# A change to a kernel

A Trainium2 kernel in raw Bass. Each change is traced through the code before it is run; then its result is given, and at the end why.

## The inputs

From the reference program:

~~~python
D_MODEL = 1024
BATCH = 1
SEQ = 256
DEPTH = 2
CTX_LEN = 256
GRID_W = 64
HEAD_DIM = 64
A_Q_HEADS = 6
A_KV_HEADS = 2
F_GROUPS = 4
F_GROUP_CH = 64
C_Q_HEADS = 6
C_KV_HEADS = 2
WINDOW = 128
Q_BLOCK = 128
ROPE_THETA = 10000.0
AXIS_ROT = HEAD_DIM // 2
D_FF = -(-8 * D_MODEL // (3 * 256)) * 256
NORM_EPS = 1e-6
NEG_INF = -1e30
Q_A_W = A_Q_HEADS * HEAD_DIM
KV_A_W = A_KV_HEADS * HEAD_DIM
F_W = F_GROUPS * F_GROUP_CH
Q_C_W = C_Q_HEADS * HEAD_DIM
KV_C_W = C_KV_HEADS * HEAD_DIM
IN_WIDTH = Q_A_W + 2 * KV_A_W + F_W + Q_C_W + 2 * KV_C_W
MIX_WIDTH = Q_A_W + F_W + Q_C_W
RMS_EPS = 1e-6
N_BRANCH = 3
A_HEADS = 6
A_WIDTH = A_HEADS * HEAD_DIM
A_BLOCK = 256
A_TOPK = 3
A_QCHUNK = 32
B_HEADS = 6
B_WIDTH = B_HEADS * HEAD_DIM
B_KV_DIM = HEAD_DIM
B_TOPK = 256
B_IDX_HEADS = 4
B_IDX_DIM = HEAD_DIM
B_QCHUNK = 128
C_GROUPS = ((128, 1), (512, 4), (2048, 16))
C_SLOTS = 4
C_HEADS = C_SLOTS * len(C_GROUPS)
C_WIDTH = C_SLOTS * HEAD_DIM
C_BLOCK = 128
def setup_inputs(seed=0):
    out = dict(first_inputs(seed))
    for name, value in second_inputs(seed + 1).items():
        if name != "x":
            out[name + "_2"] = value
    return out
def setup_inputs(seed=0):
    import zlib
    import numpy as np
    out = dict(_drawn_inputs(seed))
    spreads = {}
    factors = {'b_ada': 2.869,
     'g_mix': 3.531,
     'q_norm': 8.0,
     'k_norm': 8.0,
     'sink': 8.0,
     'norm_g_2': 3.952,
     'final_norm_g_2': 2.824}
    for name, (base, spread) in spreads.items():
        noise = np.random.default_rng([zlib.crc32(name.encode()), seed]).standard_normal(out[name].shape)
        drawn = base * np.exp(spread * noise) if base else spread * noise
        out[name] = jnp.asarray(drawn.astype(out[name].dtype))
    for name, factor in factors.items():
        out[name] = (out[name] * factor).astype(out[name].dtype)
    return out
~~~

## The kernel

This version passes the check below. Parts that the changes do not touch are left out, as marked.

~~~python
from contextlib import ExitStack
import numpy as np
import concourse.bass as bass
from concourse import mybir
ALU = mybir.AluOpType
ACT = mybir.ActivationFunctionType
AX = mybir.AxisListType
F32 = mybir.dt.float32
F32R = mybir.dt.float32r
P = 128
D = 1024
KC = D // P
HD = 64
SEQ = 256
NT = SEQ // P
DEPTH = 2
# ... lines 17 to 25 left out
UNIT = 2048
RING = 3
SPLIT = 2
# ... lines 29 to 32 left out
    def next(self, sem, k=1):
        self.n[id(sem)] = self.n.get(id(sem), 0) + k
        return self.n[id(sem)]
    def now(self, sem):
        return self.n.get(id(sem), 0)
FIRST_BLOCKS = [
    dict(pieces=[(0, 512)], kind="qk", norm=True, chunk=0),
    dict(pieces=[(896, 1408)], kind="qk", norm=False, chunk=4),
    dict(pieces=[(512, 896), (1408, 1536)], kind="v", off=0),
]
FV_A, FV_F, FV_C = 0, 128, 384
SECOND_BLOCKS = [
    dict(pieces=[(1792, 1984), (2432, 2752)], kind="qk", norm=False, chunk=8, dup=True),
    dict(pieces=[(768, 1152), (1984, 2048), (2752, 2756)], kind="v", off=0),
    dict(pieces=[(0, 512)], kind="qk", norm=False, chunk=0),
    dict(pieces=[(512, 768), (1536, 1792)], kind="qk", norm=False, chunk=4),
    dict(pieces=[(2756, 3268)], kind="qk", norm=False, chunk=13),
    dict(pieces=[(3268, 3780)], kind="qk", norm=False, chunk=17),
    dict(pieces=[(3780, 4292)], kind="qk", norm=False, chunk=21),
    dict(pieces=[(4292, 4676)], kind="v", off=452),
    dict(pieces=[(4676, 5060)], kind="v", off=836),
# ... lines 54 to 57 left out
MERGE_GATE = 5316
TURN_LAG = (3, 2)
# ... lines 60 to 66 stand in the diff
    return sum(b - a for a, b in pieces)
def proj_jobs(blocks, tiles, kv_tiles=()):
    out = []
    for b, blk in enumerate(blocks):
        w = width(blk["pieces"])
        for t in list(tiles) + list(kv_tiles):
            lo = 384 if t in kv_tiles and blk["kind"] == "qk" else 0
# ... lines 74 to 82 left out
def build_program(nc, a, consts, out):
    ctx = ExitStack()
    with ctx:
        sbuf_top = [SBUF_BASE]
        def sb(name, shape, dt=F32):
            size = 4 * int(np.prod(shape[1:]))
            t = nc.alloc_sbuf_tensor_at(name, shape, dt, offset=sbuf_top[0])
            where[name] = sbuf_top[0]
            sbuf_top[0] += -(-size // 32) * 32
            return t
        def within(name, of, at, shape, dt=F32):
            return nc.alloc_sbuf_tensor_at(name, shape, dt, offset=where[of] + at)
        def sem(name):
            return ctx.enter_context(nc.semaphore(name))
        where = {}
        resid = sb("resid", [P, 2 * NT, D])
        scr = sb("scr", [P, 2 * NT, D])
        hTh = sb("hTh", [P, KC, 4 * P], F32R)
        hTl = sb("hTl", [P, KC, 4 * P], F32R)
# ... lines 102 to 106 left out
        work = sb("work", [P, 5376])
        ident = sb("ident", [P, P])
        identr = sb("identr", [P, P], F32R)
        sel = sb("sel", [P, 2 + 2 * P])
        rope1 = sb("rope1", [P, NT, 128])
        dftC = sb("dftC", [P, 2, P])
        rope2 = sb("rope2", [P, NT, 128])
# ... lines 114 to 120 stand in the diff
        bcols = sb("bcols", [P, 96])
        mod = sb("mod", [P, DEPTH, 6, KC, 2])
        scl = sb("scl", [P, DEPTH, 2, KC, 2])
# ... lines 124 to 145 left out
        adar = within("adar", "scr", 8192, [P, 2, 512])
        mixv = within("mixv", "scr", 0, [P, 2, SEQ])
        ffh = within("ffh", "work", 0, [P, 2, 2, 512], F32R)
# ... lines 149 to 154 stand in the diff
        isc = work[:, 0:512].rearrange("p (t n) -> p t n", t=2)
        itmp = work[:, 512:768]
# ... lines 157 to 167 left out
        psum = ctx.enter_context(nc.psum_tensor("psum", [P, 8, 512], F32))
        ps = [psum[:, i, :] for i in range(8)]
        PJ, SC, TP = (0, 1, 2), (3, 4), (5, 6)
        TURN, OUT, BESIDE = (4, 5), 6, 7
        DOWN_LAST = (4, 5, 6, 7, 0, 1, 2, 3)
        WIDE = (4, 0, 1, 2, 3)
        def raw3(u, w):
            return raw[:, u % RING, 0:(UNIT // w) * w].rearrange("p (k w) -> p k w", w=w)
        def parts(n, w):
            return [x[:, n % SPLIT, 0:(UNIT // w) * w].rearrange("p (k w) -> p k w", w=w) for x in (wh, wl)]
        def norm_banks(step, l, stream):
            if stream == 1:
                return (5, 6, 7, 3) if step == "norm1" else (5, 6, 7, 4)
            if step == "norm1" and l == 1:
                return (4, 5, 6, 7)
            return (5, 6, 7, 2) if step == "norm1b" and l == 0 else (5, 6, 7, 3)
        def row_order(step, l):
            found = []
            for a_, b_ in [X, C] if step == "norm1" or (step == "norm1b" and l == 0) else [X]:
                if step == "norm1b" or (step, l) in (("norm2", 1), ("final", 1)):
                    found.append([(a_, 0), (b_, 0), (a_, 1), (a_, None), (b_, 1), (b_, None)])
                elif (step, l) == ("norm1", 1):
                    found.append([(a_, 0), (a_, 1), (b_, 0), (a_, None), (b_, 1), (b_, None)])
# ... lines 191 to 196 stand in the diff
        def n_four(l):
# ... lines 198 to 205 left out
        unit_loaded = [sem(f"unit_loaded{i}") for i in range(RING)]
# ... lines 207 to 210 left out
        setup_pe = sem("setup_pe")
        cols_ready = sem("cols_ready")
        csil_ready = sem("csil_ready")
# ... lines 214 to 216 left out
        ada_row = sem("ada_row")
# ... lines 218 to 223 stand in the diff
        xn_ready = sem("xn_ready")
        xnT_done = sem("xnT_done")
        hT_ready = sem("hT_ready")
# ... lines 227 to 234 left out
        half_used = sem("half_used")
        group_done = sem("group_done")
        evac_act = sem("evac_act")
        evac_dve = sem("evac_dve")
# ... lines 239 to 280 left out
        X, C = (0, 1), (2, 3)
# ... lines 282 to 287 left out
        def tiles_of(l):
            return X + C if l == 0 else X
        def jobs1(l):
            return proj_jobs(FIRST_BLOCKS, tiles_of(l), () if l == 0 else C)
        jobs2 = proj_jobs(SECOND_BLOCKS, X)
# ... lines 293 to 345 left out
        for step, l in program:
# ... lines 347 to 381 left out
        plan_count = Count()
        units = []
        barriers = []
        splits = []
        split_of = {}
# ... lines 387 to 389 left out
        def plan(loads, used, value, elements=UNIT):
            u = len(units)
            split_of[u] = len(splits)
            splits.append((u, elements, used, value))
            units.append((loads, (lo_ready, len(splits))))
        def wide_loads(w, pieces, u, hf):
            loads, at, wid = [], 0, width(pieces)
            for c0, c1 in pieces:
                loads.append((raw3(u, wid)[:, 0:4, at:at + c1 - c0], kview(w, 4 * hf, 4 * hf + 4, c0, c1)))
                at += c1 - c0
            return loads
        def plan_wide(w, pieces, n_groups):
            plan(wide_loads(w, pieces, len(units), 0), half_used, plan_count.next(half_used), 4 * width(pieces))
            plan(wide_loads(w, pieces, len(units), 1), group_done, plan_count.next(group_done, n_groups),
                 4 * width(pieces))
# ... lines 405 to 410 left out
        def plan_mixed(w, c0, c1, n_groups):
            plan(mixed_loads(w, c0, c1, len(units), 0), half_used, plan_count.next(half_used))
# ... lines 413 to 428 stand in the diff
                for hf in range(2):
# ... lines 430 to 465 left out
        barriers.append(len(splits))
# ... lines 467 to 469 left out
        @block.sync
# ... lines 471 to 484 stand in the diff
                    load(gates[0:2, 0, n, :], a["b_ada"][l, D * k:D * k + D].partition_broadcast(2), bias_loaded)
            def load_unit(u):
                loads, _ = units[u]
                if u >= RING:
                    sp.wait_ge(*units[u - RING][1])
                for dst, src in loads:
# ... lines 491 to 502 stand in the diff
            load(wmask[:, :, :], consts["wmask"])
# ... lines 504 to 544 left out
        def _(pe):
# ... lines 546 to 550 left out
            def bank(b):
                if b in freed:
                    pe.wait_ge(*freed.pop(b))
                return ps[b]
            def arrive(u):
                pe.wait_ge(*loaded(u))
            def have_parts(u):
                pe.wait_ge(lo_ready, split_of[u] + 1)
            def product(o, left, right, first, last):
                pe.matmul(o, left[0], right[0], start=first, stop=False)
# ... lines 561 to 568 stand in the diff
                o = bank(at)
                for k in range(KC):
                    if k % 4 == 0:
                        arrive(unit[0] + k // 4)
                    mm = pe.matmul(o[32 * (k % 4):32 * (k % 4) + 32, :], csil[:, k, :],
                                   raw3(unit[0] + k // 4, 512)[:, k % 4, :],
                                   start=(k < 4), stop=(k >= 4), skip_group_check=True)
                    if k % 4 == 3:
                        mm.then_inc(ada_half, 1)
                freed[at] = (ada_row, c.next(ada_row))
                unit[0] += 2
                ada_n[0] += 1
                return la, b, n, c.now(ada_row)
            def ada_spread(la, b, n, row_value, at=2):
                pe.wait_ge(ada_row, row_value)
                o = bank(at)
                if b // 2 in (2, 5):
                    pe.matmul(o[:, :], sel[:, 2:2 + P], adar[:, n % 2, :], start=True, stop=True)\
                        .then_inc(ada_spread_done, 1)
                else:
                    for x in range(4):
                        mm = pe.transpose(o[:, P * x:P * x + P], adar[:, n % 2, P * x:P * x + P], ident[:, :])
                    mm.then_inc(ada_spread_done, 1)
                freed[at] = (ada_kept, c.next(ada_kept))
            def ada_spread_ctx(n, at):
                o = bank(at)
                pe.matmul(o[:, :], sel[:, 2 + P:2 + 2 * P], adar[:, n % 2, :], start=True, stop=True)\
# ... lines 596 to 608 stand in the diff
                    yield
                    ada_spread(*made, BESIDE)
                    yield
# ... lines 612 to 638 stand in the diff
                o = bank(b)
                hi, lo = parts(split_of[u], 256)
                for f in halves:
                    for k in range(k0, k1):
                        mm = product(o[:, SEQ * f:SEQ * f + SEQ],
                                     (hi[:, k, P * f:P * f + P], lo[:, k, P * f:P * f + P]), rhs(k),
                                     k == k0, k == k1 - 1)
# ... lines 646 to 670 stand in the diff
                        mm.then_inc(group_done, 1)
                        freed[banks[n]] = (free, c.next(free))
                    if (hf, n) == (0, len(groups) - 1):
# ... lines 674 to 683 stand in the diff
                o = bank(b)
                for n in range(n_chunks):
                    mm = pe.transpose(o[:, P * n:P * n + P], source(n), ident[:, :])
# ... lines 687 to 692 stand in the diff
                def turn_roped(leave=0):
# ... lines 694 to 698 left out
                def between_halves(b):
                    turn_roped(len(ready) // 4 * 2)
                    if blocks is SECOND_BLOCKS and b - 1 in INDEX_AT:
# ... lines 702 to 712 stand in the diff
                            ready.append((n_roped[0], nq % 2, lo, 5 if blk.get("dup") else (hi - lo) // P))
# ... lines 714 to 785 left out
            def fourier_beside(l):
                for t0 in ((0, 2) if l == 0 else (0,)):
                    for cc in range(2):
# ... lines 789 to 792 left out
                        mm.then_inc(four_done, 1)
# ... lines 794 to 803 left out
            def wout(tiles, lhs, merged=False):
                pj[0] = 0
                for hf in range(2):
                    def left(n, t):
# ... lines 808 to 814 stand in the diff
                nt = len(tiles)
# ... lines 816 to 821 left out
                def gate_up(u, i, j):
                    for kind in range(2):
                        pe.wait_ge(lo_ready, split_of[u + kind] + 1 + 6 * j)
                        hi, lo = parts(split_of[u + kind], 256)
                        for f in range(2):
# ... lines 827 to 831 left out
                            for k in range(KC):
                                mm = product(ps[b][:, 0:n_col], (hi[:, k, P * f:P * f + P], lo[:, k, P * f:P * f + P]),
                                             (hTh[:, k, 0:n_col], hTl[:, k, 0:n_col]), k == 0, k == KC - 1)
                            mm.then_inc(gu_done, 1)
                def first_gate_up():
                    for s in range(nt // 2):
                        for kind in range(2):
                            have_parts(f0 + kind)
                            hi, lo = parts(split_of[f0 + kind], 256)
# ... lines 841 to 854 stand in the diff
                    hi, lo = parts(split_of[u], 1024)
                    for n, t in enumerate(tiles):
                        for hf in range(2):
# ... lines 858 to 861 left out
                            if i == 9 and x < 4:
                                pe.wait_ge(ysum_done, y0 + 16 * nt + 2 * nt - 4 + x + 1)
                            elif i == 9:
                                pe.wait_ge(*((silu_ready, s0 + 22) if b < 2 else (prod_done, p0 + 22)))
                            elif i < 9 and (x >= 4 or i > 0):
                                pe.wait_ge(ysum_done, y0 + 2 * nt * i + x - 3 + 4 * nt * j)
# ... lines 868 to 903 left out
            def gate_groups():
                have_parts(unit[0])
                narrow(unit[0], 0, KC, lambda k: (hTh[:, k, 0:SEQ], hTl[:, k, 0:SEQ]), evac_act)
# ... lines 907 to 924 stand in the diff
                        pe.wait_ge(masks_rounded, 1)
                    pe.wait_ge(tp_evac, c.now(tp_evac))
# ... lines 927 to 932 left out
                if step == "att2":
                    if l == 0:
                        pe.wait_ge(masks_rounded, 2)
                    pe.wait_ge(tp_evac, c.now(tp_evac))
                    attention(att[step, l], True, merge_gates(), ready2[0])
                if step == "wout1":
                    pe.wait_ge(mix_split, pairs_until("att1", l))
                    pe.wait_ge(mixT_ready, c.now(mixT_ready))
# ... lines 941 to 956 left out
        def _(act):
# ... lines 958 to 964 left out
            def norm_rows(s, step, l):
                for t, hf in row_order(step, l)[s]:
                    if hf is not None:
                        half = slice(512 * hf, 512 * hf + 512)
                        act.wait_ge(*rows_from[t][hf])
                        act.activation(scr[:, t, half], resid[:, t, half], ACT.Square, scale=D ** -0.5,
                                       accum_out=ss[:, t, hf:hf + 1]).then_inc(row_squares, 1)
                        continue
                    act.wait_ge(rstd_ready, c.next(rstd_ready))
                    for hf in range(2):
                        half = slice(512 * hf, 512 * hf + 512)
                        act.activation(scr[:, t, half], resid[:, t, half], ACT.Copy, scale=rstd[:, t:t + 1])\
                            .then_inc(xn_ready, 1)
            n_split, n_used, passed = [0], [0], [1]
            def split_ahead(ahead=SPLIT):
                while n_split[0] < min(n_used[0] + ahead, barriers[passed[0]]):
                    w = n_split[0]
                    u, m, _, _ = splits[w]
                    act.wait_ge(*loaded(u))
                    if w >= SPLIT:
                        act.wait_ge(*splits[w - SPLIT][2:])
                    act.activation(wh[:, w % SPLIT, 0:m], raw[:, u % RING, 0:m], ACT.Copy).then_inc(hi_ready, 1)
                    n_split[0] += 1
# ... lines 988 to 1108 left out
            def four_evacuated():
                act.wait_ge(four_done, c.next(four_done))
                act.activation(four[:, 0, :], ps[BESIDE], ACT.Copy).then_inc(four_evac, 1)
# ... lines 1112 to 1116 left out
            def four_led(n):
                t0, cc = n // 2 * 2, n % 2
# ... lines 1119 to 1134 stand in the diff
                            h, i = hTh[:, k, SEQ * s:SEQ * s + SEQ], o[:, SEQ * x:SEQ * x + SEQ]
                            if which == 2:
                                ins = act.activation(h, i, ACT.Copy, scale=cols[:, 48 + 8 * l + k:49 + 8 * l + k])
                            else:
# ... lines 1139 to 1144 stand in the diff
                act.activation(mmh[:, 2 * p:2 * p + 2, :], branch[:, p % 2, 2, :].rearrange("p (k n) -> p k n", k=2),
                               ACT.Copy).then_inc(merged_lead, 1)
            def ffn(l):
                nt = len(tiles_of(l))
                f0, g0, _ = ffn_first[l]
                a0 = c.now(actv_ready)
                def lead(u, j):
# ... lines 1152 to 1155 left out
                    act.wait_ge(s, v + (8 if s is gu_done else 4 * nt) * j)
                    act.activation(wh[:, w % SPLIT, :], raw[:, u % RING, :], ACT.Copy).then_inc(hi_ready, 1)
                def silu(i, j):
                    for f in range(2):
# ... lines 1160 to 1162 left out
                        act.activation(silg[:, f, 0:P * nt], ps[f][:, 0:P * nt], ACT.Silu).then_inc(silu_ready, 1)
# ... lines 1164 to 1234 left out
        def _(dve):
            c = Count()
            pj, scn = [0], [0]
            def link(ins):
                ins.then_inc(dve_chain, 1)
                dve.wait_ge(dve_chain, c.next(dve_chain))
            def own(ins, s):
                ins.then_inc(s, 1)
                dve.wait_ge(s, c.next(s))
            n_split, n_used, passed = [0], [0], [1]
            def split_ahead(ahead=SPLIT):
                while n_split[0] < min(n_used[0] + ahead, barriers[passed[0]]):
                    rest(splits[n_split[0]][0], 0)
                    n_split[0] += 1
            def rest(u, j):
                w = split_of[u]
                m = splits[w][1]
                dve.wait_ge(hi_ready, w + 1 + 6 * j)
# ... lines 1253 to 1260 stand in the diff
                dve.wait_ge(ada_half, c.next(ada_half, 2))
                if n >= 2:
                    dve.wait_ge(ada_spread_done, spread_at[n - 2])
                spread_at.append((spread_at[-1] if spread_at else 0) + (2 if la == 0 and b // 2 in (2, 5) else 1))
                o = ps[n % 2 if at is None else at]
                if b // 2 in (2, 5):
                    dve.wait_ge(bias_loaded, 32 * (la + 1))
                    own(dve.tensor_tensor(adar[:, n % 2, :], o, gates[:, 0, b // 6, 512 * (b % 2):512 * (b % 2) + 512],
                                          ALU.add), ada_row)
                else:
                    own(dve.tensor_copy(adar[:, n % 2, :], o), ada_row)
                ada_n[0] += 1
            def gate_keep(s, k, hf, at):
                dve.wait_ge(ada_spread_done, c.next(ada_spread_done))
                own(dve.tensor_copy(gates[:, s, k // 3, 512 * hf:512 * hf + 512], ps[at]), ada_kept)
            def ada_keep(la, b, at=2):
                k, hf = b // 2, b % 2
                if k in (2, 5):
                    gate_keep(0, k, hf, at)
                    return
                dve.wait_ge(ada_spread_done, c.next(ada_spread_done))
                link(dve.tensor_reduce(modp[:, :, :], ps[at].rearrange("p (n q j) -> p n j q", n=4, q=4)[:, :, 0:2, :],
                                       AX.X, ALU.add))
# ... lines 1284 to 1303 stand in the diff
                    yield
# ... lines 1305 to 1310 left out
            def norm(streams, which, l, step):
                def tail(s, kk, written):
                    dve.wait_ge(dve_chain, written)
                    at = slice(SEQ * s, SEQ * s + SEQ)
# ... lines 1315 to 1324 stand in the diff
                                waiting = None
# ... lines 1326 to 1336 left out
                            ins.then_inc(dve_chain, 1)
# ... lines 1338 to 1346 stand in the diff
                dve.wait_ge(sq_ready, c.next(sq_ready))
# ... lines 1348 to 1351 left out
            def proj(blocks, jobs, first, l):
                nq = 0
                n_normed = sum(blocks[b].get("norm", False) for b, _, _, _ in jobs)
                for b, t, lo, hi in jobs:
# ... lines 1356 to 1411 left out
                    for n, (s0, s1, dst, pat) in enumerate(segs):
                        def view(x):
                            return x.rearrange(pat["pattern"], v=2, g=3) if pat else x
                        if roped_in:
                            ins = dve.tensor_tensor(dst, view(rcos[:, s, s0:s1]), view(rsin[:, s0:s1]), ALU.add)
# ... lines 1417 to 1669 left out
            def final(n):
                for t in X:
                    for hf in range(2):
                        half = slice(512 * hf, 512 * hf + 512)
                        dve.wait_ge(xn_ready, c.next(xn_ready))
                        own(dve.tensor_tensor((resid if n == 0 else scr)[:, t, half], scr[:, t, half], grow[:, n, half],
# ... lines 1676 to 1682 stand in the diff
                    if l == 0:
# ... lines 1684 to 1730 left out
        def _(pool):
# ... lines 1732 to 1804 left out
            for step, l in program:
# ... lines 1806 to 1813 left out
                if step == "norm1b":
                    inv_sqrt(step, l)
                    rows[0] += 2 * len(tiles_of(l))
                    pool.wait_ge(hT_ready, rows[0])
                    pool.memset(scr[:, 0:len(tiles_of(l)), :], 0.0).then_inc(yzero, 1)
# ... lines 1819 to 1830 left out
                if step == "merge2":
                    for p in range(4):
                        pool.wait_ge(evac_dve, c.next(evac_dve, 3) - 1)
                        x, y = branch[:, p % 2, 0, :], branch[:, p % 2, 1, :]
# ... lines 1835 to 1841 stand in the diff
    p = np.arange(P)
    sel = np.zeros((P, 2 + 2 * P), f)
# ... lines 1844 to 1878 left out
def kernel(**inputs):
# ... lines 1880 to 1883 left out
    arrays, args, consts = {}, {}, {}
    for name in _INS:
        arr = np.ascontiguousarray(inputs[name])
        arrays[f"in_{name}"] = arr
        args[name] = nc.dram_tensor(f"in_{name}", arr.shape, _mybir.dt.from_np(arr.dtype), kind="ExternalInput").ap()
    for name, arr in tables().items():
        arrays[f"const_{name}"] = arr
        consts[name] = nc.dram_tensor(f"const_{name}", arr.shape, F32, kind="ExternalInput").ap()
# ... lines 1892 to 1895 left out
~~~

## The check

Each version is built for the chip and then run in the instruction-level simulator with its race detector on. The run must end, and the outputs must be finite and agree with the reference within bounds. A version can fail by a data race, a semaphore race, a deadlock, NaN or inf, wrong values, a read of memory that it has not written, or a refusal by the build. The simulator fills memory that was never written with NaN and refuses most reads of bytes that still belong to an earlier tile.

## Change 1, to the kernel above

~~~diff
--- before.py
+++ after.py
@@ -60,7 +60,8 @@
 HALF_GATES = [(1, 1) if i in (7, 8, 9, 10, 11) else (0, 1) if i == 18 else (1, 0) for i in range(19)]
 GATES_BY = [sum(map(sum, HALF_GATES[0:i + 1])) // 2 for i in range(19)]
 MERGE_BRANCHES = (0, 2, 1)
-ADA_HEAD = [(0, b) for b in range(4)]
+ADA_HEAD = [(0, b) for b in (0, 2, 1, 3)]
+FIRST_UNITS = (4, 9)
 ADA_BESIDE = [[(0, b) for b in range(4, 12)] + [(1, b) for b in range(4)],
               [(1, b) for b in range(4, 12)]]
 def width(pieces):
@@ -114,7 +115,6 @@
         wmask = sb("wmask", [P, NT, SEQ])
         dftL = sb("dftL", [P, NT, 512])
         gates = sb("gates", [P, 2, 2, D])
-        rows64 = sb("rows64", [64, P])
         brows = sb("brows", [96, P])
         cols = sb("cols", [P, 64])
         csil = sb("csil", [P, KC, 32])
@@ -149,6 +149,8 @@
         ffl = within("ffl", "work", 8192, [P, 2, 2, 512], F32R)
         wmaskr = within("wmaskr", "wmask", 0, [P, NT, SEQ], F32R)
         masks2r = within("masks2r", "gates", 0, [P, 4, NT, SEQ], F32R)
+        crows = within("crows", "work", 16384, [16, P])
+        grows = within("grows", "work", 16896, [48, P])
         silg = within("silg", "work", 16384, [P, 2, 512])
         mmh = within("mmh", "qkT", 0, [P, KC, SEQ], F32R)
         mml = within("mml", "qkT", 8192, [P, KC, SEQ], F32R)
@@ -191,6 +193,10 @@
                 else:
                     found.append([(a_, 0), (a_, 1), (b_, 0), (b_, 1), (a_, None), (b_, None)])
             return found
+        def rows_place(step, l, s, kk):
+            if (step, l) == ("norm1", 0):
+                return 4 * (kk // 2) + 2 * s + kk % 2 + 1
+            return 4 * s + kk + 1
         def splits_beside(step, l):
             done = slot_of(ada_slots(l) - 1, *beside_slots(l)) // 2 + 1
             return {done: (1, 1), done + 2: (2, 0)}
@@ -218,6 +224,7 @@
         ada_spread_done = sem("ada_spread_done")
         ada_kept = sem("ada_kept")
         early_loaded = sem("early_loaded")
+        lists_loaded = sem("lists_loaded")
         rows_loaded = [sem(f"rows_loaded{s}") for s in range(2)]
         mod_ready = sem("mod_ready")
         rstd_ready = sem("rstd_ready")
@@ -413,16 +420,22 @@
             plan(mixed_loads(w, c0, c1, len(units), 1), group_done, plan_count.next(group_done, n_groups))
         for step, l in program:
             if step in ("ada", "att1"):
-                for la, b in ADA_HEAD if step == "ada" else ADA_BESIDE[l]:
+                for n, (la, b) in enumerate(ADA_HEAD if step == "ada" else ADA_BESIDE[l]):
                     for hf in range(2):
                         units.append((wide_loads(a["w_ada"][la], [(512 * b, 512 * b + 512)], len(units), hf),
                                       (ada_half, plan_count.next(ada_half))))
+                    if step == "ada" and n % 2:
+                        pieces = FIRST_BLOCKS[0]["pieces"]
+                        done = (half_used, 1) if n == 1 else (group_done, len(tiles_of(l)))
+                        plan(wide_loads(a["w_in"][l], pieces, len(units), n // 2), done[0],
+                             plan_count.next(*done), 4 * width(pieces))
                 barriers.append(len(splits))
             if step in ("proj1", "proj2"):
                 blocks, jobs = (FIRST_BLOCKS, jobs1(l)) if step == "proj1" else (SECOND_BLOCKS, jobs2)
                 w = a["w_in"][l] if step == "proj1" else a["w_in_2"][l]
                 for b, blk in enumerate(blocks):
-                    plan_wide(w, blk["pieces"], sum(j[0] == b for j in jobs))
+                    if (step, l, b) != ("proj1", 0, 0):
+                        plan_wide(w, blk["pieces"], sum(j[0] == b for j in jobs))
             if step in ("wout1", "wout2"):
                 tiles = tiles_of(l) if step == "wout1" else X
                 w = a["w_out"][l] if step == "wout1" else a["w_out_2"][l]
@@ -471,14 +484,10 @@
         def _(sp):
             def load(dst, src, arrived=consts_loaded):
                 sp.dma_start(dst, src).then_inc(arrived, 16)
-            load(rows64[0:8, :], a["c"].rearrange("a (k p) -> (a k) p", p=P), early_loaded)
-            load(rows64[8:16, :], a["c_ctx"].rearrange("(k p) -> k p", p=P), early_loaded)
-            load(rows64[16:32, :], a["g_mix"].rearrange("l (k p) -> (l k) p", p=P), early_loaded)
-            load(rows64[32:48, :], a["g_ffn"].rearrange("l (k p) -> (l k) p", p=P), early_loaded)
-            load(rows64[48:64, :], a["norm_g_2"].rearrange("l (k p) -> (l k) p", p=P), early_loaded)
+            load(crows[0:8, :], a["c"].rearrange("a (k p) -> (a k) p", p=P), early_loaded)
+            load(crows[8:16, :], a["c_ctx"].rearrange("(k p) -> k p", p=P), early_loaded)
             load(ident[:, :], consts["ident"], early_loaded)
-            load(sel[:, :], consts["sel"], early_loaded)
-            load(brows[:, :], a["b_ada"].rearrange("l (k p) -> (l k) p", p=P), early_loaded)
+            load(resid[:, 0:2, :], a["x"][0].rearrange("(t p) d -> p t d", p=P), rows_loaded[0])
             def load_gate_bias(l):
                 sp.wait_ge(bias_zeroed, l + 1)
                 for n, k in enumerate((2, 5)):
@@ -491,12 +500,16 @@
                     sp.dma_start(dst, src).then_inc(unit_loaded[u % RING], 16)
             for u in range(RING):
                 load_unit(u)
-            load(resid[:, 0:2, :], a["x"][0].rearrange("(t p) d -> p t d", p=P), rows_loaded[0])
+            load(grows[0:16, :], a["g_mix"].rearrange("l (k p) -> (l k) p", p=P), lists_loaded)
+            load(grows[16:32, :], a["g_ffn"].rearrange("l (k p) -> (l k) p", p=P), lists_loaded)
+            load(grows[32:48, :], a["norm_g_2"].rearrange("l (k p) -> (l k) p", p=P), lists_loaded)
+            load(brows[:, :], a["b_ada"].rearrange("l (k p) -> (l k) p", p=P), lists_loaded)
+            load(sel[:, :], consts["sel"], lists_loaded)
             u = RING
-            while u < 2 * len(ADA_HEAD) + 2:
-                if u == 2 * RING:
+            while u <= FIRST_UNITS[1]:
+                load_unit(u)
+                if u == FIRST_UNITS[0]:
                     load(resid[:, 2:4, :], a["ctx"][0].rearrange("(t p) d -> p t d", p=P), rows_loaded[1])
-                load_unit(u)
                 u += 1
             load(rope1[:, :, :], consts["rope1"])
             load(rope2[:, :, :], consts["rope2"])
@@ -561,8 +574,7 @@
                 pe.matmul(o, left[0], right[1], start=False, stop=False)
                 return pe.matmul(o, left[1], right[0], start=False, stop=last)
             pe.wait_ge(early_loaded, 16 * N_EARLY)
-            pe.transpose(ps[0][:, 0:64], rows64[:, :], ident[0:64, 0:64])
-            pe.transpose(ps[0][:, 64:160], brows[:, :], ident[0:96, 0:96]).then_inc(setup_pe, 1)
+            pe.transpose(ps[2][:, 0:16], crows[:, :], ident[0:16, 0:16]).then_inc(setup_pe, 1)
             def ada_sums(la, b, at=None):
                 n = ada_n[0]
                 at = n % 2 if at is None else at
@@ -596,13 +608,31 @@
                     .then_inc(ada_spread_done, 1)
                 freed[at] = (ada_kept, c.next(ada_kept))
             ada_n = [0]
-            def ada_head(blocks):
-                waiting = []
-                for blk in blocks:
-                    waiting.append(ada_sums(*blk))
-                    if len(waiting) == 2:
-                        ada_spread(*waiting.pop(0))
-                ada_spread(*waiting.pop(0))
+            def start_up():
+                pe.wait_ge(csil_ready, 1)
+                norm(2, "norm1", 0)
+                made = ada_sums(*ADA_HEAD[0], 0)
+                pe.wait_ge(lists_loaded, 16 * N_LISTS)
+                pe.transpose(ps[4][:, 0:48], grows[:, :], ident[0:48, 0:48])
+                pe.transpose(ps[4][:, 64:160], brows[:, :], ident[0:96, 0:96]).then_inc(setup_pe, 1)
+                turn_rows("norm1", 0, 0, tiles=(0,))
+                ada_spread(*made)
+                made = ada_sums(*ADA_HEAD[1], 1)
+                ada_spread(*made)
+                turn_rows("norm1", 0, 0, tiles=(1,))
+            def start_between():
+                made = []
+                def sums(n):
+                    unit[0] = FIRST_UNITS[0] + 1 + 2 * (n - 2)
+                    made.append(ada_sums(*ADA_HEAD[n], 1))
+                def spread():
+                    ada_spread(*made.pop(0))
+                def in_front_of_context():
+                    spread()
+                    turn_rows("norm1", 0, 1, (0, 1))
+                    sums(3)
+                return {(0, 1): lambda: sums(2), (0, 2): in_front_of_context, (0, 3): spread,
+                        (1, 1): lambda: turn_rows("norm1", 0, 1, (2, 3))}
             def ada_beside(blocks):
                 for la, b in blocks:
                     made = ada_sums(la, b, BESIDE)
@@ -612,27 +642,24 @@
                     if la == 0 and b // 2 in (2, 5):
                         ada_spread_ctx(made[2], BESIDE)
                         yield
-            def turn_rows(s, banks):
-                for n in range(2):
-                    for kk in range(KC // 2):
-                        if kk % 2 == 0:
-                            pe.wait_ge(xn_ready, c.next(xn_ready))
-                        o = bank(banks[kk])
+            row0, xn0 = [0], [0]
+            def turn_rows(step, l, s, pairs=range(KC // 2), tiles=(0, 1)):
+                for n in tiles:
+                    for kk in pairs:
+                        pe.wait_ge(xn_ready, xn0[0] + 4 * s + 2 * n + kk // 2 + 1)
+                        b = norm_banks(step, l, s)[kk]
+                        o = bank(b) if n == 0 else ps[b]
                         for x in range(2):
                             k = 2 * kk + x
                             mm = pe.transpose(o[:, SEQ * x + P * n:SEQ * x + P * n + P],
                                               scr[:, 2 * s + n, P * k:P * k + P], ident[:, :])
                         if n == 1:
                             mm.then_inc(xnT_done, 1)
-                            freed[banks[kk]] = (hT_ready, c.next(hT_ready))
+                            freed[b] = (hT_ready, row0[0] + rows_place(step, l, s, kk))
             def norm(streams, step, l):
-                row0[0] = c.now(hT_ready)
-                turn_rows(0, norm_banks(step, l, 0))
-                if streams == 2:
-                    later.append(lambda: turn_rows(1, norm_banks(step, l, 1)))
-            def second_stream():
-                if later:
-                    later.pop()()
+                row0[0], xn0[0] = c.now(hT_ready), c.now(xn_ready)
+                c.next(hT_ready, 4 * streams)
+                c.next(xn_ready, 4 * streams)
             def narrow(u, k0, k1, rhs, free, at=None, halves=(0, 1)):
                 b = WIDE[pj[0] % 5] if at is None else at
                 pj[0] += at is None
@@ -646,25 +673,23 @@
                 if halves[-1] == 1:
                     mm.then_inc(group_done, 1)
                     freed[b] = (free, c.next(free))
-            def wide(u, groups, w, free, between=None, ring=WIDE, fresh=None):
-                order = [(hf, n) for hf in range(2) for n in range(len(groups))]
-                if fresh == 1:
-                    order = [(0, 0), (0, 1), (1, 0), (0, 2), (0, 3), (1, 1), (1, 2), (1, 3)]
+            def wide(us, groups, w, free, between=None, ring=WIDE, order=None, in_front={}, fresh=None):
                 banks, arrived = [], 0
-                for hf, n in order:
+                for hf, n in order or [(hf, n) for hf in range(2) for n in range(len(groups))]:
+                    if (hf, n) in in_front:
+                        in_front[hf, n]()
                     if hf == arrived:
-                        have_parts(u + hf)
+                        have_parts(us[hf])
                         arrived += 1
-                    hi, lo = parts(split_of[u + hf], w)
+                    hi, lo = parts(split_of[us[hf]], w)
                     lhs, c0, c1 = groups[n]
                     if hf == 0:
                         banks.append(ring[pj[0] % len(ring)])
                         pj[0] += 1
-                        if (fresh, n) in ((0, 1), (1, 2)):
-                            second_stream()
                         bank(banks[n])
                     for k in range(4):
-                        rows_at(n // 2, 4 * hf + k, fresh is not None and n % 2 == 0)
+                        if fresh and n % 2 == 0:
+                            rows_at(*fresh, n // 2, 4 * hf + k)
                         mm = product(ps[banks[n]][:, 0:c1 - c0], lhs(4 * hf + k), (hi[:, k, c0:c1], lo[:, k, c0:c1]),
                                      hf == 0 and k == 0, hf == 1 and k == 3)
                     if hf == 1:
@@ -674,10 +699,8 @@
                         mm.then_inc(half_used, 1)
                         if between:
                             between()
-            row0, later = [0], []
-            def rows_at(s, k, first):
-                if first:
-                    pe.wait_ge(hT_ready, row0[0] + 4 * s + k // 2 + 1)
+            def rows_at(step, l, s, k):
+                pe.wait_ge(hT_ready, row0[0] + rows_place(step, l, s, k // 2))
             def turn(n_chunks, source, free=tp_evac):
                 b = TP[tpn[0] % 2]
                 tpn[0] += 1
@@ -687,6 +710,12 @@
                 mm.then_inc(tp_done, 1)
                 freed[b] = (free, c.next(free))
             def proj(blocks, jobs, ring, fresh):
+                order, in_front = None, {}
+                if fresh == ("norm1", 0):
+                    in_front = start_between()
+                if fresh == ("norm1", 1):
+                    order = [(0, 0), (0, 1), (1, 0), (0, 2), (0, 3), (1, 1), (1, 2), (1, 3)]
+                    in_front = {(0, 2): lambda: turn_rows("norm1", 1, 1)}
                 pj[0] = 0
                 ready = []
                 nq = 0
@@ -702,11 +731,13 @@
                         index_scores(*INDEX_AT[b - 1])
                 for b, blk in enumerate(blocks):
                     mine = [j for j in jobs if j[0] == b]
-                    wide(unit[0], [(lambda n, t=t: (hTh[:, n, P * t:P * t + P], hTl[:, n, P * t:P * t + P]), lo, hi)
-                                   for _, t, lo, hi in mine], width(blk["pieces"]), evac_act,
-                         lambda b=b: between_halves(b), ring, fresh if b == 0 else None)
+                    first = fresh == ("norm1", 0) and b == 0
+                    wide(FIRST_UNITS if first else (unit[0], unit[0] + 1),
+                         [(lambda n, t=t: (hTh[:, n, P * t:P * t + P], hTl[:, n, P * t:P * t + P]), lo, hi)
+                          for _, t, lo, hi in mine], width(blk["pieces"]), evac_act,
+                         lambda b=b: between_halves(b), ring, *((order, in_front, fresh) if b == 0 else ()))
                     turn_roped()
-                    unit[0] += 2
+                    unit[0] = FIRST_UNITS[1] + 1 if first else unit[0] + 2
                     if blk["kind"] == "qk":
                         for _, t, lo, hi in mine:
                             n_roped[0] += 1
@@ -808,7 +839,7 @@
                         if merged and hf == 0 and t == 0 and n % 2 == 0:
                             pe.wait_ge(merged_ready, c.next(merged_ready))
                         return lhs(n, t)
-                    wide(unit[0], [(lambda n, t=t: left(n, t), 0, 512) for t in tiles], 512, evac_dve)
+                    wide((unit[0], unit[0] + 1), [(lambda n, t=t: left(n, t), 0, 512) for t in tiles], 512, evac_dve)
                     unit[0] += 2
             def ffn(l):
                 tiles = tiles_of(l)
@@ -841,14 +872,15 @@
                             for f in range(2):
                                 at = slice(SEQ * s, SEQ * s + SEQ)
                                 for k in range(KC):
-                                    rows_at(s, k, kind == 0 and f == 0)
+                                    if kind == 0 and f == 0:
+                                        rows_at("norm1b", l, s, k)
                                     mm = product(ps[2 * kind + f][:, at],
                                                  (hi[:, k, P * f:P * f + P], lo[:, k, P * f:P * f + P]),
                                                  (hTh[:, k, at], hTl[:, k, at]), k == 0, k == KC - 1)
                                 if s == nt // 2 - 1:
                                     mm.then_inc(gu_done, 1)
-                                if s == 0 and kind == 1 and f == 0:
-                                    second_stream()
+                                if nt == 4 and (s, kind, f) == (0, 1, 0):
+                                    turn_rows("norm1b", l, 1)
                 def down(u, i, j):
                     pe.wait_ge(lo_ready, split_of[u] + 1 + 6 * j)
                     pe.wait_ge(actv_ready, a0 + 2 * (i + 1) + 4 * j)
@@ -907,18 +939,18 @@
                 unit[0] += 1
             for step, l in program:
                 if step == "ada":
-                    pe.wait_ge(csil_ready, 1)
-                    ada_head(ADA_HEAD)
-                if step in ("norm1", "norm1b", "norm2"):
+                    start_up()
+                if step in ("norm1", "norm1b", "norm2") and (step, l) != ("norm1", 0):
                     norm({"norm1": 2, "norm1b": len(tiles_of(l)) // 2, "norm2": 1}[step], step, l)
+                    turn_rows(step, l, 0)
                 if step == "final":
                     c.next(xn_ready, 4)
                 if step == "proj1":
-                    proj(FIRST_BLOCKS, jobs1(l), WIDE, l)
+                    proj(FIRST_BLOCKS, jobs1(l), WIDE, ("norm1", l))
                 if step == "proj2":
                     scn[0] = 0
                     index_turns[0] = c.now(tp_evac) + 4
-                    proj(SECOND_BLOCKS, jobs2, PJ, 2)
+                    proj(SECOND_BLOCKS, jobs2, PJ, ("norm2", l))
                 if step == "att1":
                     if l == 0:
                         pe.wait_ge(consts_loaded, 16 * N_LATER)
@@ -1119,16 +1151,11 @@
                 act.wait_ge(four_done, c.next(four_done))
                 act.activation(hTh[:, 3 + cc, P * t0:P * t0 + SEQ], ps[BESIDE][:, 0:SEQ], ACT.Copy).then_inc(four_lead, 1)
             def norm(streams, which, l, step):
-                for s in range(streams):
-                    if s or l or which:
-                        split_ahead(1 + s)
-                    norm_rows(s, step, l)
-                    split_ahead(1 + s)
-                    if s == 0:
-                        if which < 2:
-                            act.wait_ge(mod_ready, 2 * l + which + 1)
-                    for kk in range(KC // 2):
-                        act.wait_ge(xnT_done, c.next(xnT_done))
+                done = c.now(xnT_done)
+                c.next(xnT_done, 4 * streams)
+                def lead_rows(s, pairs):
+                    for kk in pairs:
+                        act.wait_ge(xnT_done, done + 4 * s + kk + 1)
                         o = ps[norm_banks(step, l, s)[kk]]
                         for x in range(2):
                             k = 2 * kk + x
@@ -1139,6 +1166,26 @@
                                 ins = act.activation(h, i, ACT.Identity, bias=mod[:, l, 3 * which, k, s:s + 1],
                                                      scale=scl[:, l, which, k, s:s + 1])
                             ins.then_inc(hTh_ready, 1)
+                if (step, l) == ("norm1", 0):
+                    norm_rows(0, step, l)
+                    split_ahead(1)
+                    act.wait_ge(mod_ready, 1)
+                    lead_rows(0, (0, 1))
+                    norm_rows(1, step, l)
+                    lead_rows(1, (0, 1))
+                    split_ahead(2)
+                    act.wait_ge(mod_ready, 2)
+                    lead_rows(0, (2, 3))
+                    lead_rows(1, (2, 3))
+                    return
+                for s in range(streams):
+                    split_ahead(1 + s)
+                    norm_rows(s, step, l)
+                    split_ahead(1 + s)
+                    if s == 0:
+                        if which < 2:
+                            act.wait_ge(mod_ready, 2 * l + which + 2)
+                    lead_rows(s, range(KC // 2))
                 split_ahead()
             def lead_merged(p):
                 act.wait_ge(merged_sum, c.next(merged_sum))
@@ -1253,8 +1300,7 @@
                 dve.tensor_tensor(wl[:, w % SPLIT, 0:m], raw[:, u % RING, 0:m], wh[:, w % SPLIT, 0:m].bitcast(F32),
                                   ALU.subtract).then_inc(lo_ready, 1)
             dve.wait_ge(setup_pe, 1)
-            link(dve.tensor_copy(bcols[:, :], ps[0][:, 64:160]))
-            own(dve.tensor_copy(cols[:, :], ps[0][:, 0:64]), cols_ready)
+            own(dve.tensor_copy(cols[:, 0:16], ps[2][:, 0:16]), cols_ready)
             ada_n, spread_at = [0], []
             def ada_take(la, b, at=None):
                 n = ada_n[0]
@@ -1284,20 +1330,26 @@
                 r = 48 * la + 4 * b
                 own(dve.tensor_tensor(mod[:, la, k, 4 * hf:4 * hf + 4, :], modp[:, :, :],
                                       bcols[:, r:r + 4].unsqueeze(2).broadcast_to([P, 4, 2]), ALU.add), ada_kept)
-                if b in (3, 9):
+                if la == 0 and k == 1:
+                    half = slice(4 * hf, 4 * hf + 4)
+                    own(dve.scalar_tensor_tensor(
+                        out=scl[:, 0, 0, half, :], in0=mod[:, 0, 1, half, :], scalar=1.0,
+                        in1=cols[:, 16 + 4 * hf:20 + 4 * hf].unsqueeze(2).broadcast_to([P, 4, 2]),
+                        op0=ALU.add, op1=ALU.mult), mod_ready)
+                elif b in (3, 9):
                     n, g0 = b // 6, (16, 32)[b // 6]
                     own(dve.scalar_tensor_tensor(
                         out=scl[:, la, n, :, :], in0=mod[:, la, k, :, :], scalar=1.0,
                         in1=cols[:, g0 + 8 * la:g0 + 8 * la + 8].unsqueeze(2).broadcast_to([P, KC, 2]),
                         op0=ALU.add, op1=ALU.mult), mod_ready)
-            def ada_head(blocks):
-                waiting = []
-                for blk in blocks:
-                    ada_take(*blk)
-                    waiting.append(blk)
-                    if len(waiting) == 2:
-                        ada_keep(*waiting.pop(0))
-                ada_keep(*waiting.pop(0))
+            def start_up():
+                ada_take(*ADA_HEAD[0], 0)
+                dve.wait_ge(setup_pe, 2)
+                link(dve.tensor_copy(bcols[:, :], ps[4][:, 64:160]))
+                own(dve.tensor_copy(cols[:, 16:64], ps[4][:, 0:48]), cols_ready)
+                ada_keep(*ADA_HEAD[0])
+                ada_take(*ADA_HEAD[1], 1)
+                ada_keep(*ADA_HEAD[1])
             def ada_beside(blocks):
                 for la, b in blocks:
                     ada_take(la, b, BESIDE)
@@ -1315,10 +1367,9 @@
                     own(dve.tensor_tensor(hTl[:, 2 * kk:2 * kk + 2, at],
                                           hval[:, kk % 2, :].rearrange("p (k n) -> p k n", k=2),
                                           hTh[:, 2 * kk:2 * kk + 2, at].bitcast(F32), ALU.subtract), hT_ready)
-                for s in range(streams):
-                    split_ahead(1 + s)
+                def rows(s, pairs):
                     waiting = None
-                    for kk in range(KC // 2):
+                    for kk in pairs:
                         if kk == 2 and in_norm:
                             if waiting:
                                 tail(*waiting)
@@ -1338,9 +1389,25 @@
                         if waiting:
                             tail(*waiting)
                         waiting = (s, kk, c.next(dve_chain, 2))
-                        if kk in (0, KC // 2 - 1):
+                        if kk in (0, pairs[-1]):
                             tail(*waiting)
                             waiting = None
+                if (step, l) == ("norm1", 0):
+                    split_ahead(1)
+                    rows(0, (0, 1))
+                    ada_take(*ADA_HEAD[2], 1)
+                    ada_keep(*ADA_HEAD[2])
+                    rows(1, (0,))
+                    ada_take(*ADA_HEAD[3], 1)
+                    rows(1, (1,))
+                    ada_keep(*ADA_HEAD[3])
+                    split_ahead(2)
+                    rows(0, (2, 3))
+                    rows(1, (2, 3))
+                    return
+                for s in range(streams):
+                    split_ahead(1 + s)
+                    rows(s, range(KC // 2))
                 split_ahead()
             def head_squares(n, lo, hi):
                 h = (hi - lo) // HD
@@ -1676,7 +1743,7 @@
                                               ALU.mult), final_ready if n else resid_ready)
             for step, l in program:
                 if step == "ada":
-                    ada_head(ADA_HEAD)
+                    start_up()
                 if step == "norm1":
                     norm(2, 0, l, step)
                     c.next(xn_ready, 8)
@@ -1835,7 +1902,8 @@
                         pool.tensor_tensor(x, x, y, ALU.add).then_inc(branch_sum, 1)
                 if step in ("wout1", "wout2"):
                     c.next(evac_dve, 2 * len(tiles_of(l) if step == "wout1" else X))
-N_EARLY = 8
+N_EARLY = 3
+N_LISTS = 5
 N_LATER = 8
 def tables():
     f = np.float32
~~~

### Trace

1. The hunks, in order.
- `ADA_HEAD` becomes blocks 0, 2, 1, 3; `FIRST_UNITS = (4, 9)`.
- `rows64` goes; `crows` [16,P] at work+16384 and `grows` [48,P] at work+16896 come.
- `rows_place` orders `hT_ready`; semaphore `lists_loaded` is new.
- Planning places the first w_in halves between ada units.
- SP loads are reordered: `early_loaded` gets 3, `lists_loaded` 5, `rows_loaded[0]` moves up.
- PE: setup transpose into ps[2], `start_up`, `start_between`, `turn_rows` with `pairs` and `tiles`, `wide` with a pair of units, an order and `in_front`.
- ACT and DVE: `norm` has a special path for ("norm1", 0); `mod_ready` gains one increment.
- `N_EARLY = 3`, `N_LISTS = 5`.

2. Units. Head n=0 gives units 0,1. n=1 gives 2,3, then `plan` gives unit 4 (split 0, `half_used` 1). n=2 gives 5,6. n=3 gives 7,8, then unit 9 (split 1, `group_done` 4). This matches `FIRST_UNITS`. `wide_loads(..., n // 2)` gives hf 0 for n=1 and hf 1 for n=3. PE sums(2) sets `unit[0]`=5, sums(3) sets 7, and after block 0 it is 10. The barrier after ada is now len(splits)=2; previously it was 0. `passed` starts at [1] on both engines, so barriers[1] is used, and the proj1 splits continue past the barrier after ada.

3. Ring. Unit u waits for release of u-3. Unit 3 needs `ada_half` 1, unit 4 needs 2, unit 5 needs 3, unit 6 needs 4. Unit 7 reuses unit 4's slot and waits `lo_ready` 1. Unit 8 needs `ada_half` 5, unit 9 needs 6. Does unit 7 depend on anything behind it? Split 0 needs only unit 4, and ACT makes it after `norm_rows(0)`, DVE first in norm. DVE reaches that after `start_up`, which needs ada blocks 0 and 2 (units 0 to 3) and the lists. The lists are issued after units 0..2 with no later wait. No cycle. Context rows load after unit 4, and unit 5's load follows them, waiting on nothing new.

4. Bytes of `crows`/`grows`. `work` is 5376*4=21504 bytes. `crows` is 512 bytes at 16384..16896; `grows` takes 16896..17408. They do not overlap. `silg` shares the region and is used only in ffn. Does another early writer touch it? Lines 124 to 145 are omitted, so aliases there cannot be settled. `hval`, `modp` and such lie in unseen places. Partitions start at 0 and each transpose has identity [16,16] or [48,48], so the shapes fit. The rows loaded are 16+16+16=48.

5. Columns. Before, `cols` 0:16 held c, 16:32 g_mix, 32:48 g_ffn, 48:64 norm_g_2. Now ps[4][:,0:48] lands in 16:64 in the same order. `bcols` reads 64:160, which `brows` fills with 96. `cols_ready` is incremented twice; waiters at 1 need only c. The second increment is ordered by `own`, after the csil producer's input was copied, and `csil_ready` precedes PE's second transpose. A sole waiter at `cols_ready` 1 reads 0:16, provided it reads no others.

6. `setup_pe` counts 1, then 2. DVE waits 1, then 2. The second increment follows PE's `csil_ready` wait, whose chain passes DVE's first wait: csil comes from `cols_ready`, after DVE waited for 1. That is ordered.

7. PSUM banks on start. ps[2] takes the c transpose; DVE reads it, then `cols_ready`, then csil, then PE continues. `ada_spread` defaults to bank 2. ps[4] holds the lists. norm1 l=0 stream 0 uses `norm_banks` = (5,6,7,3); stream 1 also uses (5,6,7,4)? The code reads `if stream == 1: return (5,6,7,3) if step == "norm1" else (5,6,7,4)`. So stream 1 is (5,6,7,3), and stream 0 for norm1, l=0 falls through to (5,6,7,3). Both streams share the four banks, and ps[4] stays outside.

8. WIDE is (4,0,1,2,3), with pj 0. Block 0 groups n=0..3 use banks 4,0,1,2. Group 0 at bank 4: `bank(4)` finds no freed entry. Was ps[4] read by DVE? DVE reads it after `setup_pe` 2, then `ada_keep` of block 0. PE's `ada_spread(*ADA_HEAD[1])` waits `ada_kept` via bank 2, freed by the first spread with `ada_kept` 1, which DVE raises after both copies. So bank 4 is covered.

9. Bank 0 for group 1: `ada_sums(...,0)` set freed[0]=(ada_row,1). Bank 1 for group 2: freed[1] is set by sums 1, then by sums(2) and sums(3), and the latest entry is popped. But `in_front` for (0,2) runs `sums(3)` into bank 1 before `banks.append` of group 2 in bank 1. `bank(1)` then waits for `ada_row` 4. DVE takes block 3 after rows(1,(0,)). Group 3 uses bank 2: (0,3) runs `spread` (block 3) in bank 2 first, then `bank(2)` waits for `ada_kept` 4. DVE's `ada_keep(3)` follows rows(1,(1,)), whose turns PE issued before. No cycle so far.

10. Turn rows. `turn_rows("norm1",0,0,tiles=(0,))` runs over all four kk, with pairs 0,1 waiting `xn_ready` 1 and pairs 2,3 waiting 2. tiles=(1,) gives 3 and 4. `freed` is set to `hT_ready` of place: kk 0,1,2,3 at s=0 give 1,2,5,6; s=1 gives 3,4,7,8. DVE order is rows(0,(0,1)) 1,2; rows(1,(0)) 3; rows(1,(1)) 4; rows(0,(2,3)) 5,6; rows(1,(2,3)) 7,8. These match.

11. `rows` with pairs (0,): kk=0, in (0, pairs[-1]), tail at once. For (1,): kk=1 is the last, tail. For (0,1): both tail. For (2,3): kk=2 waits, kk=3 tails both. `hval` uses kk%2. What does the body wait for? Lines 1326 to 1336 are left out and probably hold `c.next(xnT_done)` or `hTh_ready`. 

12. `mod_ready`. DVE raises it at b=2 (1), b=3 (2), (0,9) (3), (1,3) (4), (1,9) (5). ACT waits 1 and 2 in the special path, then `2 * l + which + 2`: 3 for l=0 which=1, 4 and 5 for l=1. Pairs 0,1 need blocks 0 and 2, which the new head order supplies first. The counts hold.

13. Does the earlier context work touch live bytes? `adar = within("adar", "scr", 8192, [P, 2, 512])` covers scr bytes 8192..12288. `scr` is [P, 4, 1024] fp32, 4096 bytes a tile, so that is exactly `scr[:, 2, :]`, context tile 0. Before the change, ACT waited `mod_ready` 1 at s=0, raised after b=3 was kept, and only then ran `norm_rows(1)`. All head uses of `adar` had ended.

14. After the change ACT waits `mod_ready` 1, which now means only block 2, then runs `lead_rows(0, (0, 1))` and `norm_rows(1)`. That writes `scr[:, 2, half]` as squares and as normalised rows. Its waits are `rows_from` and `rstd_ready`, both about the context rows. Meanwhile DVE, after `rows(0, (0, 1))`, runs `ada_take(*ADA_HEAD[2], 1)`, writing `adar[:, 0, :]`, the bytes of `scr[:, 2, 0:512]`. It waits only on `ada_half` and `ada_spread_done` from PE. Neither engine waits for the other here.

15. Does a PE wait close it? PE spreads block 2 from `adar[:, 0]` in front of (0, 2), then turns context rows after `xn_ready`. PE's reads do not hold back ACT's writes to tile 2, since ACT's norm has no wait on `ada_spread_done`, and `mod_ready` 2 is awaited only after `norm_rows(1)`. Block 3 is worse: `ada_take` writes `adar[:, 1]`, bytes of `scr[:, 2, 512:1024]`, and the pairs (2, 3) that read those columns are turned only at (1, 1). Even if all were ordered, the rows there would be lost.

16. The counts, banks and ring hold in the printed lines. The fault is the shared storage of `adar` and context tile 0, whose protection was the old `mod_ready` wait. ACT's write and DVE's write (and PE's read) are unordered on every schedule, so the race detector should report it before the values are compared. The forecast is a data race in SBUF.

Verdict before the run: it fails with a data race (chance of passing: 5 in 100).

### Result

The version failed with a data race.

~~~text
RaceCondition: Single-core race (core 0)
WRITE(adar_96) without proper synchronization with prior op WRITE(scr_50) which is Activation instruction #19, but this WRITE is only synchronized with Activation instructions through #14.
Prior Instruction I-9511 : ACT Activation wait:S[rstd_ready]>=3 out=[dt.float32@scr_50_set+2048:[[4096, 128], [1, 512]]] in=[dt.float32@resid_49_set+2048:[[4096, 128], [1, 512]], 0, dt.float32@rstd_81_set+2:[[4, 128], [1, 1]], 0] func=ActivationFunctionType.Copy  update:S[xn_ready]++1
Current Instruction I-11334 : DVE TensorCopy wait:S[ada_spread_done]>=1 out=[dt.float32@adar_96_set:[[1024, 128], [1, 512]]] in=[dt.float32@psum_set+512:[[4096, 128], [1, 512]]]  update:S[ada_row]++1
~~~

## Trying a fix

Steps 13 to 15 found it: `adar_96`, written by I-11334 for head block 2, shares context tile 0 with I-9511, Activation #19, while DVE is synchronized only through #14. Head rows need bytes outside `scr`; `dftL`, exactly 4096 bytes, is likely unfilled until its table load, which must then wait.

~~~diff
--- before.py
+++ after.py
@@ -150,4 +150,7 @@
         wmaskr = within("wmaskr", "wmask", 0, [P, NT, SEQ], F32R)
         masks2r = within("masks2r", "gates", 0, [P, 4, NT, SEQ], F32R)
+        adar_head = within("adar_head", "dftL", 0, [P, 2, 512])
+        def ada_rows(n):
+            return (adar_head if n < len(ADA_HEAD) else adar)[:, n % 2, :]
         crows = within("crows", "work", 16384, [16, P])
         grows = within("grows", "work", 16896, [48, P])
@@ -515,4 +518,5 @@
             load(rope2[:, :, :], consts["rope2"])
             load(wmask[:, :, :], consts["wmask"])
+            sp.wait_ge(ada_kept, len(ADA_HEAD))
             load(dftL[:, :, :], consts["dftL"])
             load(dftC[:, :, :], consts["dftC"])
@@ -600,5 +604,5 @@
                 else:
                     for x in range(4):
-                        mm = pe.transpose(o[:, P * x:P * x + P], adar[:, n % 2, P * x:P * x + P], ident[:, :])
+                        mm = pe.transpose(o[:, P * x:P * x + P], ada_rows(n)[:, P * x:P * x + P], ident[:, :])
                     mm.then_inc(ada_spread_done, 1)
                 freed[at] = (ada_kept, c.next(ada_kept))
@@ -1315,5 +1319,5 @@
                                           ALU.add), ada_row)
                 else:
-                    own(dve.tensor_copy(adar[:, n % 2, :], o), ada_row)
+                    own(dve.tensor_copy(ada_rows(n), o), ada_row)
                 ada_n[0] += 1
             def gate_keep(s, k, hf, at):
~~~

Head blocks no longer touch `scr`, so context rows may be written while blocks 2 and 3 are made. `ada_kept` 4 follows the last head spread, and PE reaches that spread needing units up to 8, loads issued before them and split 0, so the new SP wait closes no visible cycle. The risks are left-out aliases of `dftL`, `crows` or `grows`, a table load placed elsewhere, and a later fault hidden by this one. A pass is more likely than not. Chance of passing: 73 in 100.

The patched version passed the check.

The run confirms a cure in the simulator; the patched version was not run on a chip. Head rows leave `scr`, and the early context norm stays. The patch prints the load of `dftL` behind `sp.wait_ge(ada_kept, len(ADA_HEAD))`. That `dftL` has no other early user was a guess at left-out lines, and no run tested the wait alone. It gives up issuing SP's later loads before the last head block is kept. Delaying `norm_rows(1, step, l)` instead would need DVE and PE reordered too.

## Why change 1 failed

Two names placed on the same bytes need an order between one's last use and the other's next write. Before the change, ACT had that order from `mod_ready` 1: DVE raised it at `b == 3`, after the last head block was kept. Now block (0, 2) raises it, with two head blocks still to come.

A chip could be harmed too: the Trainium skill's architecture page says engines synchronize only through semaphores and calls unsynchronized access to the same memory a real hazard.

The trace in hindsight. The forecast before the first run was right. Steps 13 and 14 decided it: the byte range, the old `mod_ready` protection and the pair of writers.

The names need care: "block 2" in step 14 is block (0, 2), but in step 15 it has to be `ADA_HEAD[2]`, block (0, 1). Block (0, 2) was spread in `start_up` from `adar[:, 1, :]`.

Step 16 is too wide in "unordered on every schedule" if it takes in block (0, 3). PE makes `sums(3)` after `turn_rows("norm1", 0, 1, (0, 1))`, which waits until ACT has written all of context tile 0, and DVE's `ada_take(*ADA_HEAD[3], 1)` waits for those sums. So that write is ordered after ACT's and is no race with it. It still comes before pairs (2, 3) are turned, so the rows there are lost, as step 15 says. The race is over `ADA_HEAD[2]`, as reported.

Step 11 guessed at left-out lines, and step 4 left other aliases of `work` open. The patched version, which keeps `crows` and `grows` there, settles that doubt for the simulator only.

To carry over. When a change splits one wait or raises its semaphore earlier, list the bytes that the old, later value protected, under every name they have, and check that some wait still orders their last use before what the released engine writes next.
